# A change to a kernel

A Trainium2 kernel in Tile for eight cores. Each change is traced through the code before it is run; then its result is given, and at the end why.

## The inputs

From the reference program:

~~~python
D_MODEL = 1024
BATCH = 1
SEQ = 2048
DEPTH = 1
HEAD_DIM = 64
ATT_Q_HEADS = 6
ATT_KV_HEADS = 2
ATT_GROUP = ATT_Q_HEADS // ATT_KV_HEADS
RET_HEADS = 6
POOL_WIDTH = D_MODEL - (ATT_Q_HEADS + RET_HEADS) * HEAD_DIM
POOL_WINDOWS = (2, 4, 8, 16)
POOL_GROUPS = len(POOL_WINDOWS)
POOL_GROUP_WIDTH = POOL_WIDTH // POOL_GROUPS
WINDOW = 128
BLOCK = 128
RET_CHUNK = 128
N_BUCKETS = 32
MAX_DISTANCE = 128
D_FF = 4 * D_MODEL
RMS_EPS = 1e-6
ROPE_BASE = 10000.0
NEG_INF = -1e30
ATT_Q_W = ATT_Q_HEADS * HEAD_DIM
ATT_KV_W = ATT_KV_HEADS * HEAD_DIM
RET_W = RET_HEADS * HEAD_DIM
IN_SIZES = (ATT_Q_W, ATT_KV_W, ATT_KV_W, RET_W, RET_W, RET_W, RET_W, POOL_WIDTH)
IN_WIDTH = sum(IN_SIZES)
SPLIT_POINTS = tuple(int(v) for v in np.cumsum(IN_SIZES)[:-1])
MIX_WIDTH = ATT_Q_W + RET_W + POOL_WIDTH
kernel_name = "hybrid_swa_retention_pool_block"
_drawn_inputs = setup_float32
def setup_float32(seed: int = 0) -> dict:
    key = jax.random.key(0)
    ks = jax.random.split(key, 12)
    f32 = jnp.float32
    nrm = lambda k, s: jax.random.normal(k, s, dtype=f32)
    return {
        "x": nrm(ks[0], (BATCH, SEQ, D_MODEL)),
        "attn_norm_g": 1.0 + 0.1 * nrm(ks[1], (DEPTH, D_MODEL)),
        "w_in": nrm(ks[2], (DEPTH, D_MODEL, IN_WIDTH)) * D_MODEL ** -0.5,
        "attn_sinks": 0.5 * nrm(ks[3], (DEPTH, ATT_Q_HEADS)),
        "rel_bias": 0.5 * nrm(ks[4], (N_BUCKETS, ATT_Q_HEADS)),
        "pool_w": nrm(ks[5], (DEPTH, POOL_GROUPS, POOL_GROUP_WIDTH, POOL_GROUP_WIDTH)) * POOL_GROUP_WIDTH ** -0.5,
        "pool_scale": 1.0 + 0.1 * nrm(ks[6], (DEPTH, POOL_WIDTH)),
        "w_out": nrm(ks[7], (DEPTH, MIX_WIDTH, D_MODEL)) * MIX_WIDTH ** -0.5,
        "mlp_norm_g": 1.0 + 0.1 * nrm(ks[8], (DEPTH, D_MODEL)),
        "w_up": nrm(ks[9], (DEPTH, D_MODEL, D_FF)) * D_MODEL ** -0.5,
        "w_down": nrm(ks[10], (DEPTH, D_FF, D_MODEL)) * D_FF ** -0.5,
        "final_norm_g": 1.0 + 0.1 * nrm(ks[11], (D_MODEL,)),
    }
def setup_float32(seed=0):
    import zlib
    import numpy as np
    out = dict(_drawn_inputs(seed))
    spreads = {}
    factors = {'attn_sinks': 8.0}
    for name, (base, spread) in spreads.items():
        noise = np.random.default_rng([zlib.crc32(name.encode()), seed]).standard_normal(out[name].shape)
        drawn = base * np.exp(spread * noise) if base else spread * noise
        out[name] = __import__('jax').numpy.asarray(drawn.astype(out[name].dtype))
    for name, factor in factors.items():
        out[name] = (out[name] * factor).astype(out[name].dtype)
    return out
def setup_inputs():
    return {k: jnp.asarray(v).astype(jnp.bfloat16) for k, v in setup_float32(0).items()}
~~~

## The kernel

This version passes the check below.

~~~python
from contextlib import ExitStack
import ml_dtypes
import numpy as np
import concourse.bass as bass
from concourse.kernels.custom_comms.operand import DstId, remote_transfer
from concourse.libnrt import TRN2_NUM_CORES_PER_NODE, PhysicalAddress, get_dma_mask_from_physical, logical_to_physical_core_id
from concourse import mybir
from concourse.masks import make_identity
F32 = mybir.dt.float32
BF = mybir.dt.bfloat16
AF = mybir.ActivationFunctionType
ALU = mybir.AluOpType
AX = mybir.AxisListType
ET = mybir.EngineType
EPS = 1e-6
NEG = -8e30
GROUPS = [list(range(8))]
def _gather_routes(slot):
    phys = [logical_to_physical_core_id(lg, slot, trn_type="TRN2") for lg in range(TRN2_NUM_CORES_PER_NODE)]
    routes = {}
    for lg, ph in enumerate(phys):
        dst = phys[lg - lg % 8]
        routes[ph] = (lg % 8, dst, get_dma_mask_from_physical(ph, dst))
    total = {}
    for _, dst, mask in routes.values():
        total[dst] = total.get(dst, 0) + bin(mask).count("1")
    return {ph: r + (total[r[1]],) for ph, r in routes.items()}
def input_shard_spec():
    return {}
def _bf(a):
    return np.ascontiguousarray(np.asarray(a, np.float32).astype(ml_dtypes.bfloat16))
def _gammas():
    return 1.0 - 2.0 ** (-5.0 - np.arange(6, dtype=np.float64))
def _rot_table():
    inv = (1.0 / (np.float32(10000.0) ** np.linspace(0.0, 1.0, 32, dtype=np.float32))).astype(np.float32)
    ang = (np.arange(2048, dtype=np.float32)[:, None] * inv[None, :]).astype(np.float32).astype(np.float64)
    t = (np.arange(2048) % 256).astype(np.float64)[:, None] + 1.0
    g = _gammas()[None, :]
    dec = np.stack([0.125 * g ** (-t), g ** t], axis=1)
    trig = np.stack([np.cos(ang), np.sin(ang)], axis=1)
    tab = dec[:, :, None, :, None] * trig[:, None, :, None, :]
    return _bf(tab.reshape(2048, 768))
def _mask_table():
    j = np.arange(128)[:, None]
    i = np.arange(128)[None, :]
    return _bf(np.concatenate([(i >= j).astype(np.float32), np.eye(128)[::-1]], axis=1))
def _core_table():
    g = _gammas()
    tab = np.zeros((8, 128, 50), np.float64)
    for c in range(8):
        for p in range(3):
            for hh in range(2):
                d = g[2 * p + hh] ** (256.0 * (c - 4))
                tab[c, hh * 64:(hh + 1) * 64, p] = 1.0 / d
                tab[c, hh * 64:(hh + 1) * 64, 3 + p] = d
        tab[c, :, 6:6 + c] = 1.0
        for t, ws in enumerate(((2, 4), (8, 16))):
            for hh, w in enumerate(ws):
                n = np.arange(16) + 1.0
                cnt = np.minimum(n, w) if c == 0 else np.full(16, float(w))
                tab[c, hh * 64:(hh + 1) * 64, 14 + t * 16:30 + t * 16] = w / cnt
                tab[c, hh * 64:(hh + 1) * 64, 48 + t] = 1.0 / w
        tab[c, :, 46] = NEG if c == 0 else 0.0
        tab[c, :, 47] = 0.0 if c == 0 else 1.0
    return tab.reshape(1024, 50).astype(np.float32)
def _bucket_table():
    dist = 255 - np.arange(512)
    n = np.maximum(dist, 0)
    large = 16 + (np.log(np.maximum(n, 1) / 16) / np.log(128 / 16) * 16).astype(np.int64)
    b = np.where(n < 16, n, np.minimum(large, 31))
    tab = np.zeros((33, 512), np.float32)
    ok = (dist >= 0) & (dist < 128)
    tab[b[ok], np.arange(512)[ok]] = 8.0
    tab[32, ~ok] = NEG
    return _bf(tab)
def kernel(tc, ins, outs):
    nc = tc.nc
    v, s, g, pe, sy = nc.vector, nc.scalar, nc.gpsimd, nc.tensor, nc.sync
    x, out = ins["x"], outs[0]
    w_in, w_out, w_up, w_down = ins["w_in"], ins["w_out"], ins["w_up"], ins["w_down"]
    rot_d = nc.inline_tensor(_rot_table(), name="rot_tab")
    mask_d = nc.inline_tensor(_mask_table(), name="mask_tab")
    core_d = nc.inline_tensor(_core_table(), name="core_tab")
    buck_d = nc.inline_tensor(_bucket_table(), name="buck_tab")
    skew_d = nc.dram_tensor("skew", [6, 512], BF)
    with (
        tc.sbuf_pool(name="keep", bufs=1) as keep,
        tc.psum_pool(name="ps", bufs=8) as pp,
        tc.manual_schedule(engines={ET.PE, ET.DVE, ET.Activation, ET.Pool, ET.SP}),
    ):
        def bank(shape, dt=F32):
            return pp.tile(shape, dt, name="bk", tag="bk")
        x_sb = keep.tile([128, 2, 1024], BF, name="x_sb")
        yT = keep.tile([128, 8, 256], BF, name="yT")
        x1 = keep.tile([128, 2, 1024], F32, name="x1")
        def wchunk(k, n):
            return keep.tile([128, k, n], BF, name="wch", tag="wch", bufs=13, padded_shape=[128, 4096 // n, n] if 4096 % n == 0 else None)
        ident = keep.tile([128, 128], BF, name="ident")
        cols = keep.tile([128, 18], F32, name="cols")
        epsc = keep.tile([128, 1], F32, name="epsc")
        r2 = keep.tile([128, 2], F32, name="r2")
        with tc.sbuf_pool(name="early", bufs=1) as ep, tc.sbuf_pool(name="tmp", bufs=2) as tp:
            xp = ep.tile([128, 1024], BF, name="xp")
            xT = ep.tile([128, 8, 384], BF, name="xT")
            rows = ep.tile([18, 128], BF, name="rows")
            maskt = ep.tile([128, 256], BF, name="maskt")
            tri, flip = maskt[:, 0:128], maskt[:, 128:256]
            cot = ep.tile([128, 50], F32, name="cot")
            rot = ep.tile([128, 2, 2, 2, 192], BF, name="rot")
            brev = ep.tile([128, 2, 6, 256], BF, name="brev")
            sink = ep.tile([128, 6], BF, name="sink")
            nsink = ep.tile([128, 6], F32, name="nsink")
            pw = ep.tile([128, 2, 128], BF, name="pw")
            ones_f = ep.tile([128, 128], F32, name="ones_f")
            buck = ep.tile([33, 512], BF, name="buck")
            relb = ep.tile([33, 6], BF, name="relb")
            rvec = ep.tile([6, 512], BF, name="rvec")
            def load_in(eng, lo, hi, parts=1, between=()):
                tl = wchunk(8, hi - lo)
                kn = 8 // parts
                for c in range(parts):
                    if c:
                        between[c - 1]()
                    (eng if c == 0 else sy).dma_start(out=tl[:, c * kn:(c + 1) * kn, :], in_=w_in[0, c * kn * 128:(c + 1) * kn * 128, lo:hi].rearrange("(k p) n -> p k n", p=128))
                return tl
            def cols_of(tiles):
                def w(kt, a, b):
                    for lo, tl in tiles:
                        n = tl.shape[2]
                        if lo <= a and b <= lo + n:
                            return tl[:, kt, a - lo:b - lo]
                    raise AssertionError((a, b))
                return w
            zero = ep.tile([128, 512], BF, name="zero")
            v.memset(zero[:], 0.0)
            g.dma_start(out=relb[0:32, :], in_=ins["rel_bias"][:, :])
            g.memset(relb[32:33, :], 1.0)
            make_identity(nc, ident[:])
            regs = []
            def load_x():
                pid = sy.partition_id()
                tok0 = pid * 256
                tokp = (pid * 256 + 1920) % 2048
                regs.extend((pid, tok0, tokp))
                for b in range(2):
                    sy.dma_start(out=x_sb[:, b, :], in_=x[0, bass.ds(tok0 + b * 128, 128), :])
            def load_small():
                s.dma_start(out=buck[:], in_=buck_d[:, :])
                s.dma_start(out=rows[0:8, :], in_=ins["attn_norm_g"][0, :].rearrange("(k p) -> k p", p=128))
                s.preload_act_table_set("natural_log_exp_and_others")
                load_x()
            w0l = load_in(s, 0, 256, 2, (load_small,))
            pid, tok0, tokp = regs
            w0 = cols_of([(0, w0l), (256, load_in(sy, 256, 512))])
            v.memset(epsc[:], EPS)
            v.memset(ones_f[:], 1.0)
            sy.dma_start(out=xp[:], in_=x[0, bass.ds(tokp, 128), :])
            g.dma_start(out=maskt[:], in_=mask_d[:, :])
            g.dma_start(out=rows[8:16, :], in_=ins["mlp_norm_g"][0, :].rearrange("(k p) -> k p", p=128))
            g.dma_start(out=rows[16:18, :], in_=ins["pool_scale"][0, :].rearrange("(k p) -> k p", p=128))
            g.dma_start(out=sink[:], in_=ins["attn_sinks"][0, :].partition_broadcast(128))
            warm = bank([128, 512])
            def warm_up(n):
                for i in range(n):
                    pe.matmul(warm[:], lhsT=zero[:, 0:128], rhs=zero[:], start=True, stop=True)
            warm_up(6)
            pb = bank([6, 512])
            pe.matmul(pb[:], lhsT=relb[:], rhs=buck[:], start=True, stop=True)
            v.tensor_copy(out=rvec[:], in_=pb[:])
            sy.dma_start(out=skew_d[:, :], in_=rvec[:])
            w2k = load_in(sy, 1024, 1408)
            sy.dma_start(out=brev[:, 1, :, :], in_=bass.AP(skew_d, 0, [[1, 128], [512, 6], [1, 256]]))
            sy.dma_start(out=cot[:], in_=core_d[bass.ds(pid * 128, 128), :])
            sy.dma_start(out=rot[:].rearrange("p b k t n -> p b (k t n)"), in_=rot_d[bass.ds(tok0, 256), :].rearrange("(b p) n -> p b n", p=128))
            w2 = cols_of([(0, w2k), (384, load_in(sy, 1408, 1792))])
            w4 = cols_of([(0, load_in(sy, 2176, 2432))])
            w1 = cols_of([(0, load_in(sy, 512, 1024))])
            w3 = cols_of([(0, load_in(sy, 1792, 2176))])
            wot, wut, wdt = [], [], []
            def load_out(c):
                wot.append(wchunk(4, 1024))
                sy.dma_start(out=wot[c][:], in_=w_out[0, c * 512:(c + 1) * 512, :].rearrange("(k p) n -> p k n", p=128))
            def load_up(c):
                sy.dma_start(out=wut[c][:], in_=w_up[0, :, c * 512:(c + 1) * 512].rearrange("(k p) n -> p k n", p=128))
            def load_down(c):
                wdt.append(wchunk(4, 1024))
                sy.dma_start(out=wdt[c][:], in_=w_down[0, c * 512:(c + 1) * 512, :].rearrange("(k p) n -> p k n", p=128))
            load_out(0)
            pc = bank([128, 18], BF)
            pe.transpose(pc[:, 0:8], rows[0:8, :], ident[0:8, 0:8])
            v.tensor_copy(out=cols[:, 0:8], in_=pc[:, 0:8])
            def x_tile(b):
                return xp[:, :] if b == 0 else x_sb[:, b - 1, :]
            ssq = ep.tile([128, 3], F32, name="ssq")
            rinv = ep.tile([128, 3], F32, name="rinv")
            nrinv = ep.tile([128, 3], F32, name="nrinv")
            lnt = ep.tile([128, 3], F32, name="lnt")
            dg = ep.tile([128, 3, 128], F32, name="dg")
            junk = tp.tile([128, 1024], BF, name="junk", tag="junk", bufs=1)
            junk1 = tp.tile([128, 1024], BF, name="junk1", tag="junk1", bufs=1)
            def row_scale(lo, hi):
                s.activation(out=lnt[:, lo:hi], in_=ssq[:, lo:hi], func=AF.Ln, scale=1.0 / 1024, bias=epsc[:])
                s.activation(out=rinv[:, lo:hi], in_=lnt[:, lo:hi], func=AF.Exp, scale=-0.5)
            def x_T(b, i):
                pt = bank([128, 4, 128], BF)
                for k in range(4):
                    pe.transpose(pt[:, k, :], x_tile(b)[:, (4 * i + k) * 128:(4 * i + k + 1) * 128], ident[:])
                return pt
            def x_T_out(b, i, pt, eng):
                if eng is v:
                    v.tensor_tensor(out=xT[:, 4 * i:4 * i + 4, b * 128:(b + 1) * 128], in0=pt[:],
                                    in1=cols[:, 4 * i:4 * i + 4].unsqueeze(2).to_broadcast([128, 4, 128]), op=ALU.mult)
                else:
                    for k in range(4):
                        kt = 4 * i + k
                        s.activation(out=xT[:, kt, b * 128:(b + 1) * 128], in_=pt[:, k, :], func=AF.Copy, scale=cols[:, kt:kt + 1])
            s.activation(out=junk[:], in_=x_tile(1), func=AF.Square, accum_out=ssq[:, 1:2])
            pts = {}
            for b in (1, 2):
                for i in range(2):
                    pts[b, i] = x_T(b, i)
            x_T_out(1, 0, pts[1, 0], v)
            x_T_out(1, 1, pts[1, 1], v)
            x_T_out(2, 0, pts[2, 0], s)
            x_T_out(2, 1, pts[2, 1], v)
            s.activation(out=junk[:], in_=x_tile(2), func=AF.Square, accum_out=ssq[:, 2:3])
            row_scale(1, 3)
            s.activation(out=junk[:], in_=x_tile(0), func=AF.Square, accum_out=ssq[:, 0:1])
            row_scale(0, 1)
            wdiag = ep.tile([128, 8, 128], BF, name="wdiag")
            g.memset(pw[:], 0.0)
            for t in range(2):
                for hh in range(2):
                    g.dma_start(out=pw[hh * 64:hh * 64 + 64, t, hh * 64:hh * 64 + 64], in_=ins["pool_w"][0, 2 * t + hh, :, :])
            g.tensor_tensor(out=wdiag[:], in0=ident[:].unsqueeze(1).to_broadcast([128, 8, 128]),
                            in1=cot[:, 6:14].unsqueeze(2).to_broadcast([128, 8, 128]), op=ALU.mult)
            pwA = ep.tile([128, 2, 128], BF, name="pwA")
            pwB = ep.tile([128, 2, 128], BF, name="pwB")
            rb = ep.tile([128, 384], F32, name="rb")
            kN = ep.tile([128, 384], BF, name="kN")
            kX = ep.tile([128, 384], BF, name="kX")
            qT = ep.tile([128, 3, 256], BF, name="qT")
            pq = [bank([128, 2, 256]), bank([128, 256])]
            def wmm(dst, w, lo, t0, t1=384):
                for kt in range(8):
                    pe.matmul(dst, lhsT=w(kt, lo, lo + 128), rhs=xT[:, kt, t0:t1], start=(kt == 0), stop=(kt == 7))
            for b in (1, 2):
                v.tensor_scalar(out=dg[:, b, :], in0=ident[:], scalar1=rinv[:, b:b + 1], scalar2=None, op0=ALU.mult)
            for b in range(2):
                for j in range(2):
                    wmm(pq[0][:, j, b * 128:(b + 1) * 128], w0, j * 128, 128 + b * 128, 256 + b * 128)
            ppt = [x_T(0, i) for i in range(2)]
            wmm(pq[1][:], w0, 256, 128)
            prb = bank([128, 384])
            for b in (1, 2):
                pe.matmul(prb[:, b * 128:(b + 1) * 128], lhsT=ones_f[:], rhs=dg[:, b, :], start=True, stop=True)
            for i in range(2):
                x_T_out(0, i, ppt[i], v)
            v.tensor_scalar(out=dg[:, 0, :], in0=ident[:], scalar1=rinv[:, 0:1], scalar2=None, op0=ALU.mult)
            g.tensor_scalar(out=nrinv[:], in0=rinv[:], scalar1=-1.0, scalar2=None, op0=ALU.mult)
            s.copy(out=rb[:, 128:384], in_=prb[:, 128:384])
            v.tensor_tensor(out=qT[:, 0:2, :], in0=pq[0][:], in1=rb[:, 128:384].unsqueeze(1).to_broadcast([128, 2, 256]), op=ALU.mult)
            pka = bank([128, 384])
            wmm(pka[:], w0, 384, 0)
            pe.matmul(prb[:, 0:128], lhsT=ones_f[:], rhs=dg[:, 0, :], start=True, stop=True)
            s.copy(out=rb[:, 0:128], in_=prb[:, 0:128])
            v.tensor_tensor(out=kN[:, 128:384], in0=pka[:, 128:384], in1=rb[:, 128:384], op=ALU.mult)
            v.tensor_tensor(out=kN[:, 0:128], in0=pka[:, 0:128], in1=rb[:, 0:128], op=ALU.mult)
            v.tensor_tensor(out=qT[:, 2, :], in0=pq[1][:], in1=rb[:, 128:384], op=ALU.mult)
            for kv in range(2):
                s.copy(out=kX[64 - kv * 64:128 - kv * 64, :], in_=kN[kv * 64:kv * 64 + 64, :])
            v.tensor_scalar(out=brev[:, 0, :, 0:128], in0=brev[:, 1, :, 0:128], scalar1=cot[:, 46:47], scalar2=None, op0=ALU.add)
            v.tensor_copy(out=brev[:, 0, :, 128:256], in_=brev[:, 1, :, 128:256])
            v.tensor_scalar(out=nsink[:], in0=sink[:], scalar1=-1.0, scalar2=None, op0=ALU.mult)
            units = [(hh, b, None) for b in (1, 0) for hh in range(2)] + [(hh, None, 2) for hh in range(2)]
            members = {u: ([(p, u[1]) for p in range(2)] if u[2] is None else [(2, b) for b in range(2)]) for u in units}
            sc = {}
            for i in range(0, 6, 2):
                for u in units[i:i + 2]:
                    hh, b, h2 = u
                    sc[u] = bank([128, 2, 256])
                    pe.matmul(sc[u][:], lhsT=flip, rhs=brev[:, b, hh:hh + 3:2, :] if h2 is None else brev[:, :, 4 + hh, :], start=True, stop=False)
                for m in range(2):
                    for u in units[i:i + 2]:
                        hh = u[0]
                        p, b = members[u][m]
                        lo = hh * 64
                        kk = kN if (2 * p + hh) // 3 == hh else kX
                        pe.matmul(sc[u][:, m, :], lhsT=qT[lo:lo + 64, p, b * 128:(b + 1) * 128],
                                  rhs=kk[lo:lo + 64, b * 128:b * 128 + 256], start=False, stop=(m == 1))
            mx = ep.tile([128, 2, 6], F32, name="mx")
            negm = ep.tile([128, 2, 6], F32, name="negm")
            den = ep.tile([128, 2, 6], F32, name="den")
            esk = ep.tile([128, 2, 6], F32, name="esk")
            def heads(tile_, u):
                hh, b, h2 = u
                return tile_[:, b, hh:hh + 3:2] if h2 is None else tile_[:, :, 4 + hh]
            prob = {}
            def softmax(u):
                hh, b, h2 = u
                nsk = nsink[:, hh:hh + 3:2] if h2 is None else nsink[:, 4 + hh:5 + hh].to_broadcast([128, 2])
                pr = ep.tile([128, 2, 256], BF, name=f"prob{units.index(u)}")
                v.tensor_reduce(out=heads(mx, u), in_=sc[u][:], axis=AX.X, op=ALU.max)
                v.scalar_tensor_tensor(out=heads(negm, u), in0=heads(mx, u), scalar=-0.125, in1=nsk, op0=ALU.mult, op1=ALU.min)
                for m in range(2):
                    p, bb = members[u][m]
                    h = 2 * p + hh
                    s.activation(out=pr[:, m, :], in_=sc[u][:, m, :], func=AF.Exp, scale=0.125, bias=negm[:, bb, h:h + 1], accum_out=den[:, bb, h:h + 1])
                prob[u] = pr
            vR = ep.tile([128, 2, 384], BF, name="vR")
            kR = ep.tile([128, 2, 384], BF, name="kR")
            qR = ep.tile([128, 2, 384], BF, name="qR")
            kRT = ep.tile([128, 3, 256], BF, name="kRT")
            qRT = ep.tile([128, 3, 256], BF, name="qRT")
            vA = ep.tile([128, 3, 128], BF, name="vA")
            def rotary(ps, b, which, dst):
                ta = tp.tile([128, 384], BF, name="rota", tag="rota")
                tb = tp.tile([128, 384], BF, name="rotb", tag="rotb")
                pv = ps.rearrange("p (a two) -> p a two", two=2)
                tav, tbv, dv = (t_.rearrange("p (a two) -> p a two", two=2) for t_ in (ta[:], tb[:], dst))
                cosv = rot[:, b, which, 0, :].unsqueeze(2).to_broadcast([128, 192, 2])
                v.scalar_tensor_tensor(out=tav, in0=pv, scalar=rinv[:, b + 1:b + 2], in1=cosv, op0=ALU.mult, op1=ALU.mult)
                for e in range(2):
                    v.scalar_tensor_tensor(out=tbv[:, :, e], in0=pv[:, :, 1 - e], scalar=rinv[:, b + 1:b + 2], in1=rot[:, b, which, 1, :], op0=ALU.mult, op1=ALU.mult)
                g.tensor_tensor(out=dv[:, :, 0], in0=tav[:, :, 0], in1=tbv[:, :, 0], op=ALU.subtract)
                g.tensor_tensor(out=dv[:, :, 1], in0=tav[:, :, 1], in1=tbv[:, :, 1], op=ALU.add)
            def tokmm(ps, b, w, lo, hi):
                for kt in range(8):
                    pe.matmul(ps, lhsT=xT[:, kt, b * 128:(b + 1) * 128], rhs=w(kt, lo, hi), start=(kt == 0), stop=(kt == 7))
            S_all = ep.tile([128, 8, 192], BF, name="S_all")
            coll = ExitStack()
            cc = coll.enter_context(tc.collective(replica_groups=GROUPS, shared_outs=[S_all[:]], sems=1))
            softmax(units[0])
            softmax(units[1])
            pk = [None, None]
            for b in range(2):
                pk[b] = bank([128, 384])
                tokmm(pk[b][:], b + 1, w2, 0, 384)
            softmax(units[2])
            rotary(pk[0][:], 0, 0, kR[:, 0, :])
            softmax(units[3])
            rotary(pk[1][:], 1, 0, kR[:, 1, :])
            for b in range(2):
                pv_ = bank([128, 384])
                tokmm(pv_[:], b + 1, w2, 384, 768)
                softmax(units[4 + b])
                s.activation(out=vR[:, b, :], in_=pv_[:], func=AF.Copy, scale=rinv[:, b + 1:b + 2])
            u_ = ep.tile([128, 2, 272], BF, name="u_")
            s2 = ep.tile([128, 2, 272], F32, name="s2")
            s4 = ep.tile([128, 272], F32, name="s4")
            s8 = ep.tile([128, 272], F32, name="s8")
            win = ep.tile([128, 2, 256], BF, name="win")
            def vq(b):
                pvq = bank([128, 512])
                tokmm(pvq[:], b + 1, w1, 0, 512)
                s.activation(out=vA[:, b + 1, :], in_=pvq[:, 0:128], func=AF.Copy, scale=rinv[:, b + 1:b + 2])
                rotary(pvq[:, 128:512], b, 1, qR[:, b, :])
            pT = {}
            def prob_T(u, eng):
                pt = bank([128, 2, 2, 128], BF)
                for m in range(2):
                    for jb in range(2):
                        pe.transpose(pt[:, m, jb, :], prob[u][:, m, jb * 128:(jb + 1) * 128], ident[:])
                t_ = ep.tile([128, 2, 2, 128], BF, name=f"pT{units.index(u)}")
                if eng is s:
                    s.copy(out=t_[:], in_=pt[:])
                else:
                    v.tensor_copy(out=t_[:], in_=pt[:])
                pT[u] = t_
            def rT(src, dst, b, eng):
                pt = bank([128, 3, 128], BF)
                for p in range(3):
                    pe.transpose(pt[:, p, :], src[:, b, p * 128:(p + 1) * 128], ident[:])
                if eng is s:
                    s.copy(out=dst[:, :, b * 128:(b + 1) * 128], in_=pt[:])
                else:
                    v.tensor_copy(out=dst[:, :, b * 128:(b + 1) * 128], in_=pt[:])
            gz = ep.tile([128, 2, 384], BF, name="gz")
            gn = ep.tile([128, 2, 384], F32, name="gn")
            pg = [None, None]
            def gate_in(b):
                pg[b] = bank([128, 384])
                tokmm(pg[b][:], b + 1, w3, 0, 384)
                v.tensor_scalar(out=gn[:, b, :], in0=pg[b][:], scalar1=nrinv[:, b + 1:b + 2], scalar2=40.0, op0=ALU.mult, op1=ALU.min)
            def gate_act(b, i):
                if i == 0:
                    s.activation(out=gn[:, b, :], in_=gn[:, b, :], func=AF.Exp)
                elif i == 1:
                    s.activation(out=gn[:, b, :], in_=gn[:, b, :], func=AF.Ln, bias=1.0)
                else:
                    s.activation(out=gn[:, b, :], in_=gn[:, b, :], func=AF.Exp, scale=-1.0)
            def gate_out(b):
                v.scalar_tensor_tensor(out=gz[:, b, :], in0=pg[b][:], scalar=rinv[:, b + 1:b + 2], in1=gn[:, b, :], op0=ALU.mult, op1=ALU.mult)
            y = ep.tile([128, 2, 768], BF, name="y")
            st_ = ep.tile([128, 6, 384], BF, name="st_")
            def inner(p):
                pss = [bank([128, 384]), bank([128, 384])]
                for hh in range(2):
                    lo = hh * 64
                    pe.matmul(pss[hh][:, 0:256], lhsT=kRT[lo:lo + 64, p, 0:128], rhs=qRT[lo:lo + 64, p, 0:256], start=True, stop=True)
                for hh in range(2):
                    lo = hh * 64
                    pe.matmul(pss[hh][:, 256:384], lhsT=kRT[lo:lo + 64, p, 128:256], rhs=qRT[lo:lo + 64, p, 128:256], start=True, stop=True)
                for hh in range(2):
                    h = 2 * p + hh
                    dst = st_[:, h, :].rearrange("p (a n) -> p a n", a=3)
                    src = pss[hh][:].rearrange("p (a n) -> p a n", a=3)
                    v.tensor_tensor(out=dst[:, 0:3:2, :], in0=src[:, 0:3:2, :], in1=tri.unsqueeze(1).to_broadcast([128, 2, 128]), op=ALU.mult)
                    s.copy(out=dst[:, 1, :], in_=src[:, 1, :])
            def att_out(b):
                po = bank([128, 6, 64])
                for u in units:
                    hh, ub, h2 = u
                    if h2 is None and ub != b:
                        continue
                    for m in range(2):
                        p, bb = members[u][m]
                        if bb != b:
                            continue
                        h = 2 * p + hh
                        for jb in range(2):
                            pe.matmul(po[:, h, :], lhsT=pT[u][:, m, jb, :], rhs=vA[:, b + jb, (h // 3) * 64:(h // 3) * 64 + 64], start=(jb == 0), stop=(jb == 1))
                v.tensor_tensor(out=y[:, b, 0:384].rearrange("p (h d) -> p h d", h=6), in0=po[:],
                                in1=den[:, b, :].unsqueeze(2).to_broadcast([128, 6, 64]), op=ALU.mult)
            def y_T(b, part, eng):
                pt = bank([128, 3, 128], BF)
                for p in range(3):
                    c = part * 384 + p * 128
                    pe.transpose(pt[:, p, :], y[:, b, c:c + 128], ident[:])
                dst = yT[:, part * 3:part * 3 + 3, b * 128:(b + 1) * 128]
                if eng is s:
                    s.copy(out=dst, in_=pt[:])
                else:
                    v.tensor_copy(out=dst, in_=pt[:])
            sq = [ep.tile([128, 6, 64], F32, name=f"sq{b}") for b in range(2)]
            ms = ep.tile([128, 2, 6], F32, name="ms")
            rpo = {}
            def ret_mm(b):
                po = rpo[b] = bank([128, 6, 64])
                for p in range(3):
                    pe.matmul(po[:, 2 * p:2 * p + 2, :].rearrange("p a b -> p (a b)"), lhsT=qRT[:, p, b * 128:(b + 1) * 128], rhs=Rb[:, p, :], start=True, stop=False)
                    for h in (2 * p, 2 * p + 1):
                        for jb in range(b + 1):
                            c = 256 if (b, jb) == (1, 1) else b * 128
                            pe.matmul(po[:, h, :], lhsT=st_[:, h, c:c + 128], rhs=vR[:, jb, h * 64:h * 64 + 64], start=False, stop=(jb == b and h % 2 == 1))
                s.activation(out=sq[b][:], in_=po[:], func=AF.Square)
                v.tensor_reduce(out=ms[:, b, :], in_=sq[b][:], axis=AX.X, op=ALU.add)
            def ret_scale(b):
                po = rpo[b]
                s.activation(out=ms[:, b, :], in_=ms[:, b, :], func=AF.Ln, scale=1.0 / 64, bias=epsc[:])
                s.activation(out=ms[:, b, :], in_=ms[:, b, :], func=AF.Exp, scale=-0.5)
                v.tensor_tensor(out=y[:, b, 384:768].rearrange("p (h d) -> p h d", h=6), in0=po[:], in1=ms[:, b, :].unsqueeze(2).to_broadcast([128, 6, 64]), op=ALU.mult)
                v.tensor_tensor(out=y[:, b, 384:768], in0=y[:, b, 384:768], in1=gz[:, b, :], op=ALU.mult)
            ph = {}
            def proj(b, n, kts, last):
                if (b, n) not in ph:
                    ph[b, n] = bank([128, 512])
                for i, kt in enumerate(kts):
                    pe.matmul(ph[b, n][:], lhsT=yT[:, kt, b * 128:(b + 1) * 128], rhs=wot[kt // 4][:, kt % 4, n * 512:(n + 1) * 512],
                              start=(i == 0 and not last), stop=(last and i == len(kts) - 1))
            prob_T(units[0], s)
            prob_T(units[1], v)
            prob_T(units[2], s)
            prob_T(units[3], v)
            vq(0)
            pu = bank([128, 3, 128])
            for p in range(3):
                for b in range(2):
                    pe.matmul(pu[:, p, :], lhsT=kR[:, b, p * 128:(p + 1) * 128], rhs=vR[:, b, p * 128:(p + 1) * 128], start=(b == 0), stop=(b == 1))
            S_own = ep.tile([128, 3, 64], BF, name="S_own")
            for hh in range(2):
                lo = hh * 64
                v.tensor_tensor(out=S_own[lo:lo + 64, :, :], in0=pu[lo:lo + 64, :, lo:lo + 64], in1=cot[lo:lo + 64, 0:3].unsqueeze(2).to_broadcast([64, 3, 64]), op=ALU.mult)
            inc = cc.remote_dma_broadcast_einops(S_all[:], S_own[:].rearrange("p a b -> p (a b)"), remote_sem=cc.sems[0], repeat="R p f -> S p R f")
            load_out(1)
            for c in range(8):
                wut.append(wchunk(8, 512))
                if c == 0:
                    g.memset(wut[0][0:1, 0, 0:1], 0.0)
                load_up(c)
            for c in range(8):
                load_down(c)
            Rb = ep.tile([128, 3, 128], BF, name="Rb")
            g.memset(Rb[:], 0.0)
            prob_T(units[4], s)
            prob_T(units[5], s)
            v.tensor_tensor(out=esk[:], in0=negm[:], in1=nsink[:].unsqueeze(1).to_broadcast([128, 2, 6]), op=ALU.subtract)
            s.activation(out=esk[:], in_=esk[:], func=AF.Exp)
            vq(1)
            v.tensor_tensor(out=den[:], in0=den[:], in1=esk[:], op=ALU.add)
            v.reciprocal(out=den[:], in_=den[:])
            cc.wait_inc(cc.sems[0], inc, acquire=[S_all[:]])
            coll.close()
            pvp = bank([128, 128])
            tokmm(pvp[:], 0, w1, 0, 128)
            s.activation(out=vA[:, 0, :], in_=pvp[:], func=AF.Copy, scale=rinv[:, 0:1])
            rT(kR, kRT, 0, s)
            rT(kR, kRT, 1, s)
            for t in range(2):
                pup = bank([128, 272])
                wmm(pup[:], w4, t * 128, 112)
                v.tensor_tensor(out=u_[:, t, :], in0=pup[:], in1=rb[:, 112:384], op=ALU.mult)
            g.tensor_scalar(out=u_[:, :, 0:16], in0=u_[:, :, 0:16], scalar1=cot[:, 47:48], scalar2=None, op0=ALU.mult)
            g.tensor_tensor(out=s2[:, :, 1:272], in0=u_[:, :, 1:272], in1=u_[:, :, 0:271], op=ALU.add)
            g.tensor_tensor(out=pwA[:], in0=pw[:], in1=cot[:, 48:50].unsqueeze(2).to_broadcast([128, 2, 128]), op=ALU.mult)
            g.tensor_scalar(out=pwB[:], in0=pw[:], scalar1=-1.0, scalar2=None, op0=ALU.mult)
            g.tensor_tensor(out=s4[:, 3:272], in0=s2[:, 1, 3:272], in1=s2[:, 1, 1:270], op=ALU.add)
            g.tensor_tensor(out=win[64:128, 0, :], in0=s2[64:128, 0, 16:272], in1=s2[64:128, 0, 14:270], op=ALU.add)
            g.tensor_tensor(out=win[0:64, 1, :], in0=s4[0:64, 16:272], in1=s4[0:64, 12:268], op=ALU.add)
            g.tensor_tensor(out=s8[64:128, 7:272], in0=s4[64:128, 7:272], in1=s4[64:128, 3:268], op=ALU.add)
            g.tensor_tensor(out=win[64:128, 1, :], in0=s8[64:128, 16:272], in1=s8[64:128, 8:264], op=ALU.add)
            g.tensor_copy(out=win[0:64, 0, :], in_=s2[0:64, 0, 16:272])
            g.tensor_tensor(out=win[:, :, 0:16], in0=win[:, :, 0:16], in1=cot[:, 14:46].rearrange("p (t n) -> p t n", t=2), op=ALU.mult)
            rT(qR, qRT, 0, s)
            rT(qR, qRT, 1, s)
            att_out(0)
            att_out(1)
            gate_in(0)
            gate_act(0, 0)
            inner(0)
            gate_act(0, 1)
            inner(1)
            gate_act(0, 2)
            inner(2)
            gate_in(1)
            gate_act(1, 0)
            y_T(0, 0, s)
            gate_act(1, 1)
            y_T(1, 0, s)
            gate_act(1, 2)
            pR = bank([128, 3, 64])
            for r in range(8):
                pe.matmul(pR[:].rearrange("p a b -> p (a b)"), lhsT=wdiag[:, r, :], rhs=S_all[:, r, :], start=(r == 0), stop=(r == 7))
            for hh in range(2):
                lo = hh * 64
                v.tensor_tensor(out=Rb[lo:lo + 64, :, lo:lo + 64], in0=pR[lo:lo + 64, :, :], in1=cot[lo:lo + 64, 3:6].unsqueeze(2).to_broadcast([64, 3, 64]), op=ALU.mult)
            gate_out(0)
            gate_out(1)
            ret_mm(0)
            ret_mm(1)
            ret_scale(0)
            ret_scale(1)
            pc = bank([128, 18], BF)
            pe.transpose(pc[:], rows[:], ident[0:18, 0:18])
            v.tensor_copy(out=cols[:, 8:18], in_=pc[:, 8:18])
            for n in range(2):
                proj(0, n, (0, 1, 2), False)
            pm = bank([128, 2, 256])
            for t in range(2):
                pe.matmul(pm[:, t, :], lhsT=pwA[:, t, :], rhs=win[:, t, :], start=True, stop=False)
                pe.matmul(pm[:, t, :], lhsT=pwB[:, t, :], rhs=u_[:, t, 16:272], start=False, stop=True)
            for t in range(2):
                s.activation(out=yT[:, 6 + t, :], in_=pm[:, t, :], func=AF.Copy, scale=cols[:, 16 + t:17 + t])
            for n in range(2):
                proj(1, n, (0, 1, 2), False)
            y_T(0, 1, s)
            y_T(1, 1, v)
        with tc.sbuf_pool(name="late", bufs=1, reuse_waits="tile") as lp:
            x1b = lp.tile([128, 2, 1024], BF, name="x1b", tag="x1b")
            x1T = lp.tile([128, 8, 256], BF, name="x1T")
            aT = lp.tile([128, 32, 256], BF, name="aT")
            ss2 = lp.tile([128, 2], F32, name="ss2")
            junk2 = lp.tile([128, 1024], BF, name="junk2")
            pieces = ((0, 128, 1), (128, 64, 2), (192, 32, 4), (224, 32, 4))
            got = [lp.tile([128, 8, 1024 // ng], BF, name=f"got{i}") for i, (_, _, ng) in enumerate(pieces)]
            gfc = {ng: lp.tile([128, 1024 // ng], BF, name=f"gf{ng}") for ng in (1, 2, 4)}
            pair = {ng: lp.tile([128, 128], F32, name=f"pair{ng}") for ng in (2, 4)}
            x1c = [None] + [lp.tile([128, 1024 // ng], F32, name=f"x1c{i}") for i, (_, _, ng) in enumerate(pieces) if i]
            r2c = lp.tile([128, 4], F32, name="r2c")
            for ng in (1, 2, 4):
                m, w = 128 // ng, 1024 // ng
                for q in range(ng):
                    g.dma_start(out=gfc[ng][q * m:q * m + m, :], in_=ins["final_norm_g"][q * w:(q + 1) * w].partition_broadcast(m))
            for ng in (2, 4):
                m = 128 // ng
                for q in range(ng):
                    g.tensor_scalar(out=pair[ng][q * m:q * m + m, :].rearrange("p (a b) -> p a b", a=ng),
                                    in0=ident[q * m:q * m + m, q * m:q * m + m].unsqueeze(1).to_broadcast([m, ng, m]),
                                    scalar1=1.0 / 1024, scalar2=None, op0=ALU.mult)
            def x1_T(b, n):
                pt = bank([128, 4, 128], BF)
                for k in range(4):
                    kt = n * 4 + k
                    pe.transpose(pt[:, k, :], x1b[:, b, kt * 128:(kt + 1) * 128], ident[:])
                v.tensor_tensor(out=x1T[:, n * 4:n * 4 + 2, b * 128:(b + 1) * 128], in0=pt[:, 0:2, :],
                                in1=cols[:, 8 + n * 4:10 + n * 4].unsqueeze(2).to_broadcast([128, 2, 128]), op=ALU.mult)
                for k in range(2, 4):
                    kt = n * 4 + k
                    s.activation(out=x1T[:, kt, b * 128:(b + 1) * 128], in_=pt[:, k, :], func=AF.Copy, scale=cols[:, 8 + kt:9 + kt])
            def x1_out(b, n):
                sl = slice(n * 512, (n + 1) * 512)
                v.tensor_tensor(out=x1[:, b, sl], in0=ph[b, n][:], in1=x_sb[:, b, sl], op=ALU.add)
                s.copy(out=x1b[:, b, sl], in_=x1[:, b, sl])
            for i, (b, n) in enumerate(((0, 0), (0, 1), (1, 0), (1, 1))):
                proj(b, n, (6, 7, 3, 4, 5), True)
                x1_out(b, n)
                if i in (1, 2):
                    x1_T(0, i - 1)
            def up(pz, t2, t0, t1):
                for t in range(2):
                    c = (t2 * 2 + t) * 128
                    for kt in range(8):
                        pe.matmul(pz[:, t, t0:t1], lhsT=wut[c // 512][:, kt, c % 512:c % 512 + 128], rhs=x1T[:, kt, t0:t1], start=(kt == 0), stop=(kt == 7))
            def relu2(pz, t2):
                rl = lp.tile([128, 2, 256], F32, name="rl", tag="rl", bufs=3)
                s.activation(out=rl[:], in_=pz[:], func=AF.Relu)
                v.tensor_tensor(out=aT[:, t2 * 2:t2 * 2 + 2, :], in0=pz[:], in1=rl[:], op=ALU.mult)
            pzs = [bank([128, 2, 256]) for _ in range(3)]
            up(pzs[0], 0, 0, 128)
            x1_T(1, 0)
            up(pzs[1], 1, 0, 128)
            x1_T(1, 1)
            up(pzs[2], 2, 0, 128)
            for b in range(2):
                s.activation(out=junk2[:], in_=x1[:, b, :], func=AF.Square, accum_out=ss2[:, b:b + 1])
            for t2 in range(3):
                up(pzs[t2], t2, 128, 256)
                relu2(pzs[t2], t2)
            v.tensor_scalar(out=r2[:], in0=ss2[:], scalar1=1.0 / 1024, scalar2=EPS, op0=ALU.mult, op1=ALU.add)
            v.reciprocal(out=r2[:], in_=r2[:])
            for t2 in range(3, 16):
                pz = bank([128, 2, 256])
                up(pz, t2, 0, 256)
                relu2(pz, t2)
            for i, (t0, m, ng) in enumerate(pieces):
                w = 1024 // ng
                for q in range(ng if i else 0):
                    p0, b = t0 % 128, t0 // 128
                    g.tensor_copy(out=x1c[i][q * m:q * m + m, :], in_=x1[p0:p0 + m, b, q * w:(q + 1) * w])
                    g.tensor_copy(out=r2c[q * m:q * m + m, i:i + 1], in_=r2[p0:p0 + m, b:b + 1])
            obs = [lp.tile([128, 1024 // ng], BF, name=f"ob{i}") for i, (_, _, ng) in enumerate(pieces)]
            st3 = [lp.tile([128, 4], F32, name=f"st{i}") for i in range(len(pieces))]
            tgs = [lp.tile([128, 1024 // ng], F32, name=f"tg{i}") for i, (_, _, ng) in enumerate(pieces)]
            def down(i, mid=None):
                t0, m, ng = pieces[i]
                w = 1024 // ng
                if i == 0:
                    pds = [bank([128, 512]), bank([128, 512])]
                else:
                    pds = [bank([128, w])]
                for kt in range(32):
                    if kt == 14 and mid is not None:
                        mid()
                    for n in range(max(ng, 2)):
                        o = pds[n][:] if i == 0 else pds[0][n * m:n * m + m, :]
                        ww = 512 if i == 0 else w
                        pe.matmul(o, lhsT=aT[:, kt, t0:t0 + m], rhs=wdt[kt // 4][:, kt % 4, n * ww:(n + 1) * ww], start=(kt == 0), stop=(kt == 31))
                if i == 0:
                    x2 = lp.tile([128, 1024], F32, name="x2", tag="x1b")
                else:
                    x2 = lp.tile([128, w], F32, name=f"x2{i}", tag="x2", bufs=1, padded_shape=[128, 512])
                for n, pd in enumerate(pds):
                    ww = 512 if i == 0 else w
                    sl = slice(n * ww, (n + 1) * ww)
                    sc = r2[:, 0:1] if i == 0 else r2c[:, i:i + 1]
                    xin = x1[:, 0, sl] if i == 0 else x1c[i][:]
                    v.scalar_tensor_tensor(out=x2[:, sl], in0=pd[:], scalar=sc, in1=xin, op0=ALU.mult, op1=ALU.add)
                    s.activation(out=junk2[:, sl], in_=x2[:, sl], func=AF.Square, accum_out=st3[i][:, n:n + 1])
                    v.tensor_tensor(out=tgs[i][:, sl], in0=x2[:, sl], in1=gfc[ng][:, sl], op=ALU.mult)
            def scale(i):
                t0, m, ng = pieces[i]
                st = st3[i]
                if i == 0:
                    v.tensor_tensor(out=st[:, 2:3], in0=st[:, 0:1], in1=st[:, 1:2], op=ALU.add)
                    s.activation(out=st[:, 2:3], in_=st[:, 2:3], func=AF.Ln, scale=1.0 / 1024, bias=epsc[:])
                else:
                    pn = bank([128, 2])
                    pe.matmul(pn[:, 0:1], lhsT=pair[ng][:], rhs=st[:, 0:1], start=True, stop=True)
                    s.activation(out=st[:, 2:3], in_=pn[:, 0:1], func=AF.Ln, bias=epsc[:])
                s.activation(out=st[:, 3:4], in_=st[:, 2:3], func=AF.Exp, scale=-0.5)
                h = 512 // ng
                v.tensor_scalar(out=obs[i][:, 0:h], in0=tgs[i][:, 0:h], scalar1=st[:, 3:4], scalar2=None, op0=ALU.mult)
                s.activation(out=obs[i][:, h:2 * h], in_=tgs[i][:, h:2 * h], func=AF.Copy, scale=st[:, 3:4])
            down(0)
            scale(0)
            down(1)
            down(2, lambda: scale(1))
            down(3, lambda: scale(2))
            scale(3)
            routes = [_gather_routes(slot) for slot in range(2)]
            with tc.collective(replica_groups=GROUPS, shared_outs=[t_[:] for t_ in got], sems=len(pieces)) as cc:
                for arm in tc.SwitchCoreId([ET.Pool, ET.SP, ET.Activation], n=256):
                    rank, dst, mask, total = routes[arm.node_id_4 & 1][arm.pa.phys]
                    pa = PhysicalAddress.from_phys(dst)
                    for i, (t0, m, ng) in enumerate(pieces):
                        cc.remote_dma_fused([remote_transfer(dst_ids=[DstId(rid=pa.rid, pnc=pa.pnc)], dma_engine_mask=mask,
                                                             remote_sem=cc.sems[i].sem, src=obs[i][:], dst=got[i][:, rank, :])])
                        if rank == 0:
                            w = 1024 // ng
                            cc.wait_inc(cc.sems[i], total, acquire=[got[i][:]])
                            ov = out[0, :, :].rearrange("(r t) n -> t r n", r=8)[t0:t0 + m]
                            for q in range(ng):
                                (sy, s)[q % 2].dma_start(out=ov[:, :, q * w:(q + 1) * w], in_=got[i][q * m:q * m + m, :, :])
~~~

## The check

Each version is built for the chip and then run in the instruction-level simulator with its race detector on. The run must end, and the outputs must be finite and agree with the reference within bounds. A version can fail by a data race, a semaphore race, a deadlock, NaN or inf, wrong values, a read of memory that it has not written, or a refusal by the build. The simulator fills memory that was never written with NaN and refuses most reads of bytes that still belong to an earlier tile. Tile gives a tile its slot at its first write; tiles of one tag take their slots in the order in which the code first writes them, while other ready work may be reordered; a deadlock over slots is found when the kernel is built. The race detector takes semaphore waits and drains, with what follows from them, as order. Queue order serves between TensorE's matmuls and transposes, except in the row-tile case below; on another engine it does not order a compute instruction's write after an earlier compute instruction's read, whatever the distance. It also counts as data races, when nothing orders them, two engines on one PSUM bank and 32-partition quadrant, reads included; two matmuls from different row tiles of one tiling mode into one bank and quadrant; and two Pool instructions in which different Q7 cores both read or both write the same 16 partitions, the cores being counted from each operand's start partition. A wait on an engine's compute instruction covers its earlier compute instructions. Most reads of SBUF or PSUM bytes last written under another tensor's name are refused, padding included.

## Change 1, to the kernel above

~~~diff
--- before.py
+++ after.py
@@ -167,10 +167,10 @@
             pb = bank([6, 512])
             pe.matmul(pb[:], lhsT=relb[:], rhs=buck[:], start=True, stop=True)
             v.tensor_copy(out=rvec[:], in_=pb[:])
+            sy.dma_start(out=cot[:], in_=core_d[bass.ds(pid * 128, 128), :])
             sy.dma_start(out=skew_d[:, :], in_=rvec[:])
             w2k = load_in(sy, 1024, 1408)
             sy.dma_start(out=brev[:, 1, :, :], in_=bass.AP(skew_d, 0, [[1, 128], [512, 6], [1, 256]]))
-            sy.dma_start(out=cot[:], in_=core_d[bass.ds(pid * 128, 128), :])
             sy.dma_start(out=rot[:].rearrange("p b k t n -> p b (k t n)"), in_=rot_d[bass.ds(tok0, 256), :].rearrange("(b p) n -> p b n", p=128))
             w2 = cols_of([(0, w2k), (384, load_in(sy, 1408, 1792))])
             w4 = cols_of([(0, load_in(sy, 2176, 2432))])
@@ -225,8 +225,7 @@
             x_T_out(2, 1, pts[2, 1], v)
             s.activation(out=junk[:], in_=x_tile(2), func=AF.Square, accum_out=ssq[:, 2:3])
             row_scale(1, 3)
-            s.activation(out=junk[:], in_=x_tile(0), func=AF.Square, accum_out=ssq[:, 0:1])
-            row_scale(0, 1)
+            g.scalar_tensor_tensor(out=junk1[:], in0=x_tile(0), scalar=1.0, in1=x_tile(0), op0=ALU.mult, op1=ALU.mult, accum_out=ssq[:, 0:1])
             wdiag = ep.tile([128, 8, 128], BF, name="wdiag")
             g.memset(pw[:], 0.0)
             for t in range(2):
@@ -249,24 +248,32 @@
             for b in range(2):
                 for j in range(2):
                     wmm(pq[0][:, j, b * 128:(b + 1) * 128], w0, j * 128, 128 + b * 128, 256 + b * 128)
-            ppt = [x_T(0, i) for i in range(2)]
             wmm(pq[1][:], w0, 256, 128)
             prb = bank([128, 384])
             for b in (1, 2):
                 pe.matmul(prb[:, b * 128:(b + 1) * 128], lhsT=ones_f[:], rhs=dg[:, b, :], start=True, stop=True)
-            for i in range(2):
-                x_T_out(0, i, ppt[i], v)
+            ppt = [x_T(0, i) for i in range(2)]
+            s.copy(out=rb[:, 128:384], in_=prb[:, 128:384])
+            x_T_out(0, 0, ppt[0], s)
+            v.tensor_tensor(out=qT[:, 0:2, :], in0=pq[0][:], in1=rb[:, 128:384].unsqueeze(1).to_broadcast([128, 2, 256]), op=ALU.mult)
+            x_T_out(0, 1, ppt[1], v)
+            row_scale(0, 1)
+            pka = bank([128, 384])
+            wmm(pka[:, 128:384], w0, 384, 128)
             v.tensor_scalar(out=dg[:, 0, :], in0=ident[:], scalar1=rinv[:, 0:1], scalar2=None, op0=ALU.mult)
             g.tensor_scalar(out=nrinv[:], in0=rinv[:], scalar1=-1.0, scalar2=None, op0=ALU.mult)
-            s.copy(out=rb[:, 128:384], in_=prb[:, 128:384])
-            v.tensor_tensor(out=qT[:, 0:2, :], in0=pq[0][:], in1=rb[:, 128:384].unsqueeze(1).to_broadcast([128, 2, 256]), op=ALU.mult)
-            pka = bank([128, 384])
-            wmm(pka[:], w0, 384, 0)
+            v.tensor_tensor(out=kN[:, 128:384], in0=pka[:, 128:384], in1=rb[:, 128:384], op=ALU.mult)
+            def tokmm(ps, b, w, lo, hi, kts=range(8)):
+                for kt in kts:
+                    pe.matmul(ps, lhsT=xT[:, kt, b * 128:(b + 1) * 128], rhs=w(kt, lo, hi), start=(kt == 0), stop=(kt == 7))
+            pk = [None, None]
+            pk[0] = bank([128, 384])
+            tokmm(pk[0][:], 1, w2, 0, 384, range(4))
+            wmm(pka[:, 0:128], w0, 384, 0, 128)
             pe.matmul(prb[:, 0:128], lhsT=ones_f[:], rhs=dg[:, 0, :], start=True, stop=True)
             s.copy(out=rb[:, 0:128], in_=prb[:, 0:128])
-            v.tensor_tensor(out=kN[:, 128:384], in0=pka[:, 128:384], in1=rb[:, 128:384], op=ALU.mult)
+            v.tensor_tensor(out=qT[:, 2, :], in0=pq[1][:], in1=rb[:, 128:384], op=ALU.mult)
             v.tensor_tensor(out=kN[:, 0:128], in0=pka[:, 0:128], in1=rb[:, 0:128], op=ALU.mult)
-            v.tensor_tensor(out=qT[:, 2, :], in0=pq[1][:], in1=rb[:, 128:384], op=ALU.mult)
             for kv in range(2):
                 s.copy(out=kX[64 - kv * 64:128 - kv * 64, :], in_=kN[kv * 64:kv * 64 + 64, :])
             v.tensor_scalar(out=brev[:, 0, :, 0:128], in0=brev[:, 1, :, 0:128], scalar1=cot[:, 46:47], scalar2=None, op0=ALU.add)
@@ -288,6 +295,8 @@
                         kk = kN if (2 * p + hh) // 3 == hh else kX
                         pe.matmul(sc[u][:, m, :], lhsT=qT[lo:lo + 64, p, b * 128:(b + 1) * 128],
                                   rhs=kk[lo:lo + 64, b * 128:b * 128 + 256], start=False, stop=(m == 1))
+                if i == 0:
+                    tokmm(pk[0][:], 1, w2, 0, 384, range(4, 8))
             mx = ep.tile([128, 2, 6], F32, name="mx")
             negm = ep.tile([128, 2, 6], F32, name="negm")
             den = ep.tile([128, 2, 6], F32, name="den")
@@ -324,18 +333,13 @@
                     v.scalar_tensor_tensor(out=tbv[:, :, e], in0=pv[:, :, 1 - e], scalar=rinv[:, b + 1:b + 2], in1=rot[:, b, which, 1, :], op0=ALU.mult, op1=ALU.mult)
                 g.tensor_tensor(out=dv[:, :, 0], in0=tav[:, :, 0], in1=tbv[:, :, 0], op=ALU.subtract)
                 g.tensor_tensor(out=dv[:, :, 1], in0=tav[:, :, 1], in1=tbv[:, :, 1], op=ALU.add)
-            def tokmm(ps, b, w, lo, hi):
-                for kt in range(8):
-                    pe.matmul(ps, lhsT=xT[:, kt, b * 128:(b + 1) * 128], rhs=w(kt, lo, hi), start=(kt == 0), stop=(kt == 7))
             S_all = ep.tile([128, 8, 192], BF, name="S_all")
             coll = ExitStack()
             cc = coll.enter_context(tc.collective(replica_groups=GROUPS, shared_outs=[S_all[:]], sems=1))
             softmax(units[0])
             softmax(units[1])
-            pk = [None, None]
-            for b in range(2):
-                pk[b] = bank([128, 384])
-                tokmm(pk[b][:], b + 1, w2, 0, 384)
+            pk[1] = bank([128, 384])
+            tokmm(pk[1][:], 2, w2, 0, 384)
             softmax(units[2])
             rotary(pk[0][:], 0, 0, kR[:, 0, :])
             softmax(units[3])
@@ -516,6 +520,12 @@
             att_out(0)
             att_out(1)
             gate_in(0)
+            pR = bank([128, 3, 64])
+            for r in range(8):
+                pe.matmul(pR[:].rearrange("p a b -> p (a b)"), lhsT=wdiag[:, r, :], rhs=S_all[:, r, :], start=(r == 0), stop=(r == 7))
+            for hh in range(2):
+                lo = hh * 64
+                v.tensor_tensor(out=Rb[lo:lo + 64, :, lo:lo + 64], in0=pR[lo:lo + 64, :, :], in1=cot[lo:lo + 64, 3:6].unsqueeze(2).to_broadcast([64, 3, 64]), op=ALU.mult)
             gate_act(0, 0)
             inner(0)
             gate_act(0, 1)
@@ -528,12 +538,6 @@
             gate_act(1, 1)
             y_T(1, 0, s)
             gate_act(1, 2)
-            pR = bank([128, 3, 64])
-            for r in range(8):
-                pe.matmul(pR[:].rearrange("p a b -> p (a b)"), lhsT=wdiag[:, r, :], rhs=S_all[:, r, :], start=(r == 0), stop=(r == 7))
-            for hh in range(2):
-                lo = hh * 64
-                v.tensor_tensor(out=Rb[lo:lo + 64, :, lo:lo + 64], in0=pR[lo:lo + 64, :, :], in1=cot[lo:lo + 64, 3:6].unsqueeze(2).to_broadcast([64, 3, 64]), op=ALU.mult)
             gate_out(0)
             gate_out(1)
             ret_mm(0)
~~~

### Trace

1. The diff, in order.
 - The `cot` load moves ahead of the `skew_d` store on `sy`.
 - The sum of squares of tile 0 goes from ScalarE to `g.scalar_tensor_tensor(out=junk1[:], ..., accum_out=ssq[:, 0:1])`. `row_scale(0, 1)` moves down.
 - `ppt` transposes go after `pq[1]` and `prb`. `x_T_out(0, 0)` goes to `s`.
 - `pka` is split into columns 128:384 and 0:128. `tokmm` is defined earlier and takes `kts`. `pk[0]` is accumulated as kt 0-3, then kt 4-7 inside the score loop.
 - The old `tokmm` goes, and `pk[1]` alone follows the softmaxes.
 - `pR` and the `Rb` writes move up to after `gate_in(0)`.

2. The `cot` move. The load reads `core_d` at `pid * 128`; `pid, tok0, tokp = regs` is set earlier, after `w0l`. Nothing writes `cot` elsewhere, and its readers (`wdiag`, `brev[:, 0]`, `S_own` and others) all come later in the code. The `skew_d` store still precedes the `brev` load, with `rvec` from `pb` before it. Closed.

3. The Pool sum: what does it read and write? `x_tile(0)` is `xp[:, :]`, 128 partitions of 1024 bf16, loaded by `sy`. `junk1` is [128, 1024] BF and had no writer or reader, so this is its first write. `ssq[:, 0:1]` is a column apart from the 1:2 and 2:3 that ScalarE writes. All operands are in SBUF, so the PSUM ban on Pool is respected. All start at partition 0, so each Q7 core keeps its own 16 partitions. The value is (x·1.0)·x summed, as Square gave.

4. Is the Pool operand form accepted? The Trainium skill (GPSIMD reference) speaks of elementwise and cross-partition work on this engine; it does not say whether a scalar-tensor-tensor with an accumulator output is built for Pool. The passing code uses `scalar_tensor_tensor` on `v` only, and its printed compute calls on `g` are only `tensor_tensor`, `tensor_scalar`, copies and memsets. No printed line refuses it and none proves it; this remains the open risk.

5. Does `junk1` overflow SBUF? Per partition, `keep`: 4096 + 4096 + 8192 + 13·8192 + 256 + 160 = 123296 bytes. `early` sums, with 32-byte padding, to about 79040. `tmp`: 2048 + 2048 + 1536 + 1536 = 7168. Total 209504, against about 212,800. It fits with about 3,300 bytes to spare, with `junk1` counted.

6. Order among ScalarE, VectorE and Pool around `rinv[:, 0]`. ScalarE: `rb[:, 128:384]` copy, `x_T_out(0, 0)`, then `row_scale(0, 1)`, which waits on Pool's sum. VectorE: `qT[:, 0:2]`, `x_T_out(0, 1)`, then `dg[:, 0, :]`. Pool: sum, `pw` work, `wdiag`, then `nrinv` after `rinv`. Does a cycle exist? Pool's sum needs only `xp`; `wdiag` needs only `ident` and `cot`. None waits on a later ScalarE or PE item, so no cycle.

7. PSUM slots, 8, tag `bk`, in order of first write: warm 1, pb 2, pc 3, pts 4-7, `pq[0]` 8, `pq[1]` 9, `prb` 10, `ppt` 11-12, `pka` 13, `pk[0]` 14, scores 15-20, `pk[1]` 21.
 - `pq[1]` takes warm's place and `prb` that of pb; pc and the pts are evacuated by VectorE and ScalarE instructions written earlier.
 - The last scores need `pq[0]`, `pq[1]`, `prb` and both `ppt` freed. Their last readers are `qT[:, 0:2]`, `qT[:, 2]`, `rb[:, 0:128]` and `x_T_out`, all before the score loop and none reading a score.
 - Live at score 20: six scores, `pk[0]`, and at most `pka`: eight. `pk[1]` needs `pka` freed, by the `kN` products. The first `pv_` needs one more: softmax and `rotary(pk[0])` release it with no need of `pv_`. Closed.

8. `pka` in two groups. First trip kt=0 writes columns 128:384 from tokens 128:384, 256 wide, `start`; kt=7 stops. The second group's kt=0 `start` on columns 0:128 clears the bank's bits, not the data (the Trainium skill, PSUM page), and the first group is finished. VectorE reads `pka[:, 128:384]` for `kN` while PE wants the same bank: that read is written before the second group, so same-bank tracking orders it. `prb` has the same shape: ScalarE's copy of 128:384 precedes the 0:128 matmul in the code. Token 0:128 of `xT` comes from both `x_T_out(0, ...)` calls, written earlier.

9. `pk[0]` split. `range(4)`: kt=0 starts, kt=3 neither; `range(4, 8)`: kt=7 stops. Does an intervening `start` hit its bank? The matmuls between go to `pka`, `prb` and two scores, all other live tiles in other banks, so the bits survive. Operands: `xT` columns 128:256 exist, and `w(kt, 0, 384)` falls in `w2k`, loaded by `sy` without waiting on later PE work. The first reader is `rotary(pk[0])`, after kt=7. The call `tokmm` uses default `kts` elsewhere, and the definition precedes every use.

10. ScalarE form of `x_T_out(0, 0)`: four copies scaled by `cols[:, kt:kt+1]`, kt 0-3, each into `xT[:, kt, 0:128]`. `cols[:, 0:8]` was written earlier. ScalarE may read PSUM, and the bank is not shared with `ppt[1]`. Values match the old product.

11. `pR` earlier. `cc.wait_inc(..., acquire=[S_all[:]])` and `coll.close()` come before it. `wdiag` is complete, and `Rb` was zeroed by `g.memset(Rb[:], 0.0)` above, with a tracked write by VectorE after it. `cot[:, 3:6]` is loaded. Slots: `pg[0]` and `pR` live, `inner` adds two at a time, freed by VectorE and ScalarE; VectorE frees `pR` before `inner`'s products. Sends (`S_own`) precede the wait and depend on no later PE work, so no core can hold another. `ret_mm` still reads `Rb` afterwards. Closed.

12. Weighing: orders, slots, accumulation and bytes all close. The riskiest new access is the Pool `accum_out` into `ssq[:, 0:1]`. Its data order closes through the later `row_scale(0, 1)`, but its legality on Pool rests on no printed line. The forecast is a pass, with a build refusal as the main alternative.

Verdict before the run: it passes the check (chance of passing: 62 in 100).

### Result

The version was refused by the build.

~~~text
ValueError: I-223: Engine Pool is invalid for TensorScalarPtr instruction. Must be DVE. A scalar_tensor_tensor runs only on the Vector engine (DVE), and the compiler refuses the program. Use nc.vector.scalar_tensor_tensor
~~~

## Trying a fix

Step 4 named this fault: I-223 refuses engine Pool for TensorScalarPtr, the instruction behind `g.scalar_tensor_tensor` into `junk1` and `ssq[:, 0:1]`. The sum has to leave Pool without returning to ScalarE; VectorE is the engine named by the message. No other Pool call has this form.

~~~diff
--- before.py
+++ after.py
@@ -226,5 +226,5 @@
             s.activation(out=junk[:], in_=x_tile(2), func=AF.Square, accum_out=ssq[:, 2:3])
             row_scale(1, 3)
-            g.scalar_tensor_tensor(out=junk1[:], in0=x_tile(0), scalar=1.0, in1=x_tile(0), op0=ALU.mult, op1=ALU.mult, accum_out=ssq[:, 0:1])
+            v.scalar_tensor_tensor(out=junk1[:], in0=x_tile(0), scalar=1.0, in1=x_tile(0), op0=ALU.mult, op1=ALU.mult, accum_out=ssq[:, 0:1])
             wdiag = ep.tile([128, 8, 128], BF, name="wdiag")
             g.memset(pw[:], 0.0)
~~~

VectorE accepts the form and keeps the sum off ScalarE. It waits only for `xp`, whose load needs nothing from VectorE, so no cycle arises; `row_scale(0, 1)` still waits for `ssq[:, 0:1]`. `junk1` is counted in 209504 of about 212,800 bytes. PSUM slots are unchanged. The remaining risks are the accumulator's meaning, which no printed VectorE call shows, and a fault hidden behind the refusal; a pass is likelier. Chance of passing: 86 in 100.

The patched version passed the check.

The pass confirms that VectorE accepts the form with `accum_out` and that no second fault lay behind the refusal; the patched version was not run on a chip. The patch cures the fault. It gives up Pool as the sum's engine: the sum now stands in VectorE's queue before the `dg` products. "The sum has to leave Pool" is too strong: the message bars the instruction, not every way to form the sum there.

## Why change 1 failed

The message states the deciding rule: a `scalar_tensor_tensor` runs only on the Vector engine. No order of events, slot count or operand placement matters, and the rule names the instruction, not `accum_out`. Before the change this sum was an `s.activation` with `AF.Square`, and the `scalar_tensor_tensor` calls in `softmax`, `rotary`, `gate_out` and `down` all went through `v`, which protected them.

On a chip. The build refuses this version, so no program exists and nothing reaches a chip.

The trace in hindsight. Step 4 asked the right question and left it open: "No printed line refuses it and none proves it". Step 12 then forecast a pass with a build refusal as the main alternative. Step 4's own observation should have weighed more: every `scalar_tensor_tensor` in the passing code is on `v`, while the printed compute calls on `g` are only `tensor_tensor`, `tensor_scalar`, copies and memsets. That is a warning and not a proof.

Step 3 checked memory space, cores and arithmetic, but not whether the engine has the instruction.

Recounted, step 5 holds: 123296 + 79040 + 7168 = 209504 bytes, about 3,300 under the limit of about 212,800. The trace named no second fault, and the patched version, which keeps every other line of the change, showed none.

To carry over. When a change moves work to Pool, check that the exact instruction is allowed there, apart from its operands: `scalar_tensor_tensor` is accepted only on the Vector engine, and its use solely on `v` in the passing code is a warning.
